# A change to a kernel

A Trainium2 kernel in raw Bass. Each change is traced through the code before it is run; then its result is given, and at the end why.

## The inputs

From the reference program:

~~~python
D_MODEL = 1024
BATCH = 1
SEQ = 512
DEPTH = 2
N_BRANCHES = 4
BRANCH_WIDTH = D_MODEL // 4
HEAD_DIM = 64
N_HEADS = BRANCH_WIDTH // HEAD_DIM
HGRN_CHUNK = 64
IDX_HEADS = 8
IDX_DIM = 32
TOPK_MAX = 256
Q_BLOCK = 128
ROPE_THETA = 10000.0
RWKV_W_LORA = 32
RWKV_A_LORA = 32
RWKV_V_LORA = 32
RWKV_G_LORA = 64
RWKV_COLS = 3 * BRANCH_WIDTH + RWKV_W_LORA + RWKV_A_LORA + RWKV_G_LORA
D_FF = 4 * D_MODEL
NORM_EPS = 1e-6
RWKV_GN_EPS = 64e-5
MASK_VALUE = -1e30
COL_SIZES = (
    BRANCH_WIDTH, BRANCH_WIDTH, BRANCH_WIDTH, BRANCH_WIDTH,
    BRANCH_WIDTH, BRANCH_WIDTH, BRANCH_WIDTH,
    IDX_HEADS * IDX_DIM, IDX_DIM, IDX_HEADS,
    RWKV_COLS,
    BRANCH_WIDTH, BRANCH_WIDTH, BRANCH_WIDTH, N_HEADS,
    N_BRANCHES * D_MODEL,
)
IN_COLS = sum(COL_SIZES)
kernel_name = 'hybrid_gated_hgrn2_dsa_rwkv7_fox'
F32 = jnp.float32
_drawn_inputs = setup_inputs
def setup_inputs(seed: int = 0) -> dict:
    key = jax.random.key(seed)
    ks = jax.random.split(key, 32)
    W = BRANCH_WIDTH
    def nrm(k, shape, scale):
        return scale * jax.random.normal(k, shape, F32)
    def gain(k, n):
        return 1.0 + nrm(k, (DEPTH, n), 0.02)
    return {
        'x': nrm(ks[0], (BATCH, SEQ, D_MODEL), 1.0),
        'norm_mix_pre': gain(ks[1], D_MODEL),
        'norm_mix_post': gain(ks[2], D_MODEL),
        'norm_mlp_pre': gain(ks[3], D_MODEL),
        'norm_mlp_post': gain(ks[4], D_MODEL),
        'w_in': nrm(ks[5], (DEPTH, D_MODEL, IN_COLS), D_MODEL ** -0.5),
        'w_branch': nrm(ks[6], (DEPTH, N_BRANCHES, W, D_MODEL), W ** -0.5),
        'w_out': nrm(ks[7], (DEPTH, D_MODEL, D_MODEL), D_MODEL ** -0.5),
        'hgrn_lb_logits': nrm(ks[8], (DEPTH, W), 1.0),
        'hgrn_norm_w': gain(ks[9], HEAD_DIM),
        'fox_f_bias': 2.0 + nrm(ks[10], (DEPTH, N_HEADS), 0.5),
        'rwkv_mu': jax.random.uniform(ks[11], (DEPTH, RWKV_COLS), F32),
        'rwkv_w0': -3.0 + nrm(ks[12], (DEPTH, W), 1.0),
        'rwkv_w2': nrm(ks[13], (DEPTH, RWKV_W_LORA, W), 0.5 * RWKV_W_LORA ** -0.5),
        'rwkv_a0': nrm(ks[14], (DEPTH, W), 0.5),
        'rwkv_a2': nrm(ks[15], (DEPTH, RWKV_A_LORA, W), RWKV_A_LORA ** -0.5),
        'rwkv_g2': nrm(ks[16], (DEPTH, RWKV_G_LORA, W), RWKV_G_LORA ** -0.5),
        'rwkv_k_k': 0.85 + nrm(ks[17], (DEPTH, W), 0.05),
        'rwkv_k_a': 1.0 + nrm(ks[18], (DEPTH, W), 0.05),
        'rwkv_r_k': nrm(ks[19], (DEPTH, N_HEADS, HEAD_DIM), 0.1),
        'rwkv_ln_w': gain(ks[20], W),
        'rwkv_ln_b': nrm(ks[21], (DEPTH, W), 0.02),
        'rwkv_v0': nrm(ks[22], (DEPTH - 1, W), 0.5),
        'rwkv_v1': nrm(ks[23], (DEPTH - 1, W, RWKV_V_LORA), W ** -0.5),
        'rwkv_v2': nrm(ks[24], (DEPTH - 1, RWKV_V_LORA, W), RWKV_V_LORA ** -0.5),
        'w_up': nrm(ks[25], (DEPTH, D_MODEL, D_FF), D_MODEL ** -0.5),
        'w_down': nrm(ks[26], (DEPTH, D_FF, D_MODEL), D_FF ** -0.5),
    }
def setup_inputs(seed=0):
    import zlib
    import numpy as np
    out = dict(_drawn_inputs(seed))
    spreads = {}
    factors = {'norm_mlp_pre': 2.72,
     'norm_mlp_post': 2.907,
     'hgrn_norm_w': 13.517,
     'rwkv_ln_w': 19.107,
     'rwkv_ln_b': 18.539,
     'norm_mix_post': 2.749,
     'fox_f_bias': 5.521,
     'rwkv_r_k': 4.058}
    for name, (base, spread) in spreads.items():
        noise = np.random.default_rng([zlib.crc32(name.encode()), seed]).standard_normal(out[name].shape)
        drawn = base * np.exp(spread * noise) if base else spread * noise
        out[name] = jnp.asarray(drawn.astype(out[name].dtype))
    for name, factor in factors.items():
        out[name] = (out[name] * factor).astype(out[name].dtype)
    return out
~~~

## The kernel

This version passes the check below. Parts that the changes do not touch are left out, as marked.

~~~python
import numpy as np
import concourse.bass as bass
from concourse import mybir
from contextlib import ExitStack
LAYERS, T, D = 2, 512, 1024
P = 128
KT = D // P
W = D // 4
HD = 64
H = W // HD
NT = T // P
FT = W // P
IH, IDIM, TOPK = 8, 32, min(256, T // 4)
DFF = 4 * D
QUARTERS = 4
EPS, GN_EPS = 1e-6, 64e-5
NEG = -8e30
TAKEN = -3e38
CH = KT * P
CHM = CH + FT * P
A_Q, A_F, A_I, A_G = 0, 256, 512, 768
B_Q, B_K, B_V, B_IQ, B_IK, B_IW = 1024, 1280, 1536, 1792, 2048, 2080
C_R, C_K, C_V, C_L = 2088, 2344, 2600, 2856
D_Q, D_K, D_V, D_F, GATE = 2984, 3240, 3496, 3752, 3756
SM_IK, SM_F, SM_IW = 0, 32, 64
PROJ_A = (("aq", "fm", 2), ("af", "fm", 2), ("ai", "tm", 2), ("ag", "fm", 2))
PROJ_B = (("bs", "fm", 1), ("bq", "fm", 2), ("bk", "fm", 2), ("biq", "fm", 2), ("bv", "tm", 2))
PROJ_C = (("cr", "fm", 2), ("ck", "fm", 2), ("cv", "fm", 2), ("cl", "fm", 1))
PROJ_D = (("dq", "fm", 2), ("dk", "fm", 2), ("dv", "tm", 2))
DENSE = []
# ... lines 31 to 39 left out
INDEX = {(n, i): k for k, (n, i, _, _) in enumerate(DENSE)}
TAKEN_BY = {e: [sum(x[3] == e for x in DENSE[:k + 1]) for k in range(MLP0)] for e in ("act", "dve")}
ACT0, DVE0 = TAKEN_BY["act"][-1], TAKEN_BY["dve"][-1]
CHUNK_OF = [sum(not x[0].startswith("branch") for x in DENSE[:k + 1]) - 1 for k in range(MLP0)]
LAST_OF_CHUNK = {c: k for k, c in enumerate(CHUNK_OF)}
MLP_CHUNK0 = CHUNK_OF[-1] + 1
CHUNKS = MLP_CHUNK0 + 16 * QUARTERS
NA, NB, NC, ND = (sum(n for _, _, n in x) for x in (PROJ_A, PROJ_B, PROJ_C, PROJ_D))
RUNS = (("proj", 0, 0, NA + NB + NC), ("merge", 0, NA + NB + NC, 2 * KT), ("proj", NA + NB + NC, NA + NB + NC + 2 * KT, ND),
# ... lines 49 to 51 left out
for name, _, _, _ in DENSE:
    _n += FT if name.startswith("branch") else KT
    END.append(_n)
def schedule():
    reach, taken, gated = {}, {}, {}
    at = 0
    def place(key, steps, limit):
        nonlocal at
        at = max(at, min(at + steps, END[INDEX[limit]]))
        reach[key], taken[key], gated[key] = at, at - TAKE_LAG, at - GATE_LAG
    def all_of(key, last):
        nonlocal at
        end = END[INDEX[last]]
        at = max(at, end)
        reach[key], taken[key], gated[key] = at, max(end, at - TAKE_LAG), max(end, at - GATE_LAG)
    all_of("A", ("ag", 1))
    for lv in range(8):
        place(("a_level", lv), FILL["a_level"][lv], ("cl", 0))
    for c in range(NT + 1):
        place(("a_keys", c), FILL["a_keys"], ("cl", 0))
    for c in range(NT):
        place(("a_chunk", c), FILL["a_chunk"], ("cl", 0))
    for i in range(2):
        place(("a_norm", i), FILL["a_norm"], ("cl", 0))
    all_of("B", ("bv", 1))
    for r in range(7):
        place(("b_rope", r), FILL["b_rope"], ("branch0", KT - 1))
    for i in range(3 * IH):
        place(("b_ix", i), FILL["b_ix"], ("branch0", KT - 1))
    for r in range(TOPK // 8):
        place(("b_topk", r), FILL["b_topk"], ("branch0", KT - 1))
    for i in range(16):
        for n in range(2):
            place(("b_att", i, n), FILL["b_att"][n], ("branch0", KT - 1))
    all_of("C", ("cl", 0))
    for i in range(4):
        place(("c_prep", i), FILL["c_prep"][i], ("branch1", KT - 1))
    for c in range(NT):
        place(("c_mask", c), FILL["c_mask"], ("dk", 1))
        for lv in range(1, 7):
            for n in range(2):
                place(("c_level", c, lv, n), FILL["c_level"][n], ("dk", 1))
        for i in range(3):
            place(("c_out", c, i), FILL["c_out"][i], ("dk", 1))
    for i in range(2):
        place(("c_norm", i), FILL["c_norm"], ("dv", 1))
    all_of("D", ("dv", 1))
    for i in range(2):
        place(("d_prep", i), FILL["d_prep"], ("branch2", KT - 1))
    for i in range(16):
        for n in range(2):
            place(("d_att", i, n), FILL["d_att"][n], ("branch2", KT - 1))
    all_of("rest", ("out", KT - 1))
    return reach, taken, gated
TAKE_LAG, GATE_LAG = 4, 8
FILL = {"a_level": (8, 8, 8, 8, 8, 8, 8, 8), "a_keys": 2, "a_chunk": 2, "a_norm": 4, "b_rope": 2, "b_ix": 1, "b_topk": 5,
        "b_att": (1, 1), "c_prep": (4, 4, 4, 20), "c_mask": 3, "c_level": (1, 1), "c_out": (2, 2, 2), "c_norm": 4,
        "d_prep": 4, "d_att": (2, 2)}
REACH, TAKEN_TO, GATED_TO = schedule()
PC, _n = {}, 0
for name, n in (("pre", 8), ("post", 8), ("mpre", 8), ("mpost", 8), ("hgw", 1), ("lb0", 2), ("lb1", 2),
                ("foxb", 1), ("mu", 7), ("w0", 2), ("a0", 2), ("kk", 2), ("ka", 2), ("rk", 2), ("lnw", 2),
                ("lnb", 2), ("v0", 2), ("flag", 1)):
    PC[name] = _n
    _n += n
NPAR = _n
PAR = NPAR + 256 + 64 + 256
# ... lines 119 to 123 left out
NCON = _n
LEVELS = [2 ** i for i in range(7)]
def constants():
# ... lines 127 to 132 left out
    def rot(dim):
        half, r = dim // 2, j % dim
        return np.where((r < half) & (i == j + half), -1.0, 0.0) + np.where((r >= half) & (i == j - half), 1.0, 0.0)
# ... lines 136 to 148 left out
    m = np.zeros((P, 2, len(LEVELS), P), np.float32)
    for k, n in enumerate(LEVELS):
        same = i // (2 * n) == j // (2 * n)
        m[:, 0, k] = same & (i % (2 * n) < n) & (j % (2 * n) >= n)
        m[:, 1, k] = m[:, 0, k].T
    rope = np.zeros((P, 4, T), np.float32)
    for k, dim in enumerate((HD, IDIM)):
        inv = (1.0 / (np.float32(10000.0) ** (np.arange(0, dim, 2, dtype=np.float32) / np.float32(dim)))).astype(np.float32)
        ang = np.arange(T, dtype=np.float32)[None, :] * inv[:, None]
        rope[:, 2 * k] = np.tile(np.cos(ang), (2 * P // dim, 1))
        rope[:, 2 * k + 1] = np.tile(np.sin(ang), (2 * P // dim, 1))
    return c, m.reshape(P, -1), rope.reshape(P, -1)
class Signal:
    def __init__(self, handle, name, per_layer):
        self.handle, self.name, self.per_layer, self.count = handle, name, per_layer, 0
    def at(self, layer, k):
        return self.handle, layer * self.per_layer + k
    def up(self, times=1):
        self.count += times
        return self.handle, 1
def trunk_kernel(nc, x_in, wproj, wmerge, wrest, par_in, con_in, mask_in, rope_in, out):
    f32, f32r, u8 = mybir.dt.float32, mybir.dt.float32r, mybir.dt.uint8
    ALU, ACT, AX = mybir.AluOpType, mybir.ActivationFunctionType, mybir.AxisListType
    nc.disable_value_cache = True
    MUL, ADD, SUB = ALU.mult, ALU.add, ALU.subtract
    ctx = ExitStack()
    with ctx:
        def sb(name, shape, dt=f32):
            return ctx.enter_context(nc.sbuf_tensor(name, shape, dt))
        signals = []
        def signal(name, per_layer):
            signals.append(Signal(ctx.enter_context(nc.semaphore(name)), name, per_layer))
            return signals[-1]
# ... lines 182 to 187 left out
        slab = sb("slab", [P, 20, FT * T])
# ... lines 189 to 204 left out
        ps = [ctx.enter_context(nc.psum_tensor(f"bank{i}", [P, 512], f32)) for i in range(8)]
        def S(i, half=None):
            v = slab[:, i, :].rearrange("p (t n) -> p t n", t=FT)
            return v if half is None else v[:, half, :]
        def C(name, lo=0, hi=P, n=P):
            return con[lo:hi, CC[name]:CC[name] + n]
        def pcol(name, i=0, lo=0, hi=P):
            return par[lo:hi, PC[name] + i:PC[name] + i + 1]
        def heads(ap):
            return ap.rearrange("p (h t) -> p h t", h=H)
        def over_heads(ap):
            return ap[:, None, :].to_broadcast([P, H, P])
        def halves(ap, n, half):
            return ap.rearrange("p (b two n) -> p b two n", two=2, n=n)[:, :, half, :]
        def packed(ap, n):
            return ap.rearrange("p (b n) -> p b n", n=n)
        def level_half(side, k, n, half):
            m = (side * len(LEVELS) + k) * P
            v = halves(msk[:, m:m + P], n, half)
            return v[:, None, :, :].to_broadcast([P, H, P // (2 * n), n])
        def level(side, k):
            m = (side * len(LEVELS) + k) * P
            return over_heads(msk[:, m:m + P])
        def half(i):
            return slab[:, i // 2, (i % 2) * T:(i % 2 + 1) * T]
# ... lines 230 to 234 left out
        once = ctx.enter_context(nc.semaphore("tables_loaded"))
        x_loaded = ctx.enter_context(nc.semaphore("x_loaded"))
        masks_ready = ctx.enter_context(nc.semaphore("masks_ready"))
        cleared = ctx.enter_context(nc.semaphore("buffers_cleared"))
        carrier = ctx.enter_context(nc.semaphore("wait_carrier"))
        stored = ctx.enter_context(nc.semaphore("out_stored"))
        rope_in_ = signal("rope_loaded", 16)
        w_arrived = [ctx.enter_context(nc.semaphore(f"weights_arrived_{s}")) for s in range(2)]
        par_loaded = signal("params_loaded", 16)
        x_tiles = signal("x_updated", 2 * KT)
        dense_done = signal("dense_done", MLP0 + 16 * QUARTERS)
        w_hi_done = signal("weights_hi_ready", CHUNKS)
        w_split = signal("weights_split", CHUNKS)
        act_took = signal("act_took_dense", ACT0 + 8 * QUARTERS)
        dve_took = signal("dve_took_dense", DVE0 + 8 * QUARTERS)
        dve_step = signal("dve_step", 246)
        act_step = signal("act_step", 8)
        squared = signal("squared", 4 * KT)
        sumsq = signal("sum_of_squares", 4 * KT)
        var_ready = signal("variance_ready", 4)
        rstd_done = signal("rstd_by_exp", 4)
        h_raw = signal("h_ready", 2 * KT)
        h_hi = signal("h_hi_ready", 2 * KT)
        h_ready = signal("h_split", 2 * KT)
        a_prep = signal("a_gate_logit_ready", 1)
        a_ln = signal("a_log_gate_ready", 1)
# ... lines 261 to 290 left out
        at_tr = signal("probs_transposed", 32)
        at_pt = signal("probs_taken", 32)
        at_pv = signal("attention_ready", 2 * NT)
        at_o = signal("attention_taken", 2 * NT)
        d_abs = signal("d_forget_logit_ready", 1)
        d_ln = signal("d_softplus_ready", 1)
        d_c = signal("d_cumulated", 1)
        d_bc = signal("d_cumulated_broadcast", H)
        d_bcu = signal("d_broadcast_taken", H)
        c_mix = signal("c_shifted", 1)
        c_act = signal("c_lora_hidden_ready", 1)
        c_lw = signal("c_lora_out_ready", 4)
        c_sg = signal("c_lora_out_taken", 4)
        c_g = signal("c_gate_ready", 2)
        c_vh = signal("c_value_hidden_ready", 1)
        c_vhc = signal("c_value_hidden_copied", 1)
        c_vg = signal("c_value_gate_ready", 2)
        c_vgs = signal("c_value_gate_taken", 2)
        c_sq = signal("c_squares_ready", 4)
# ... lines 310 to 342 left out
        acc0 = signal("acc_cleared", 1)
        u_ready = signal("hidden_ready", 4 + 8 * QUARTERS)
        block = ctx.enter_context(nc.Block())
        ONCE = 16 * 2
        @block.sync
        def _(sp):
            sp.dma_start(con[:, :], con_in).then_inc(once, 16)
            NM = 2 * len(LEVELS) * P
# ... lines 351 to 367 left out
        def _(pe):
# ... lines 369 to 371 left out
            with pe.Fori(0, LAYERS) as L:
                step = [0]
                def product3(o_, stat, mov, first, last):
                    mm(o_, stat[0], mov[0], start=first, stop=False)
                    mm(o_, stat[0], mov[1], start=False, stop=False)
                    return mm(o_, stat[1], mov[0], start=False, stop=last)
                def weights(c, off, k):
                    w0 = off + k * P
                    return [w[:, c % 2, w0:w0 + P] for w in wsp]
                def begin(d):
                    name, i, _, _ = DENSE[d]
                    n = int(name[-1]) if name.startswith("branch") else None
                    if n is None:
                        pe.wait_ge(*w_split.at(L, CHUNK_OF[d] + 3))
                    elif i == 0:
                        pe.wait_ge(*(y_ready.at(L, n // 2 + 1) if n % 2 == 0 else at_o.at(L, (n // 2 + 1) * NT)))
                    if name == "out" and i == 0:
                        pe.wait_ge(*m_split.at(L, KT))
                    if d >= 4:
                        taker = DENSE[d - 4][3]
                        pe.wait_ge(*{"act": act_took, "dve": dve_took}[taker].at(L, TAKEN_BY[taker][d - 4]))
                def dense(place_):
                    for s_ in range(step[0], REACH[place_]):
                        d = sum(e <= s_ for e in END)
                        name, i, kind, _ = DENSE[d]
                        k = s_ - (END[d - 1] if d else 0)
                        if k == 0:
                            begin(d)
                        o_ = ps[(BANK0 + d) % 4]
                        if kind == "tm":
                            tt, first_k = k // 2, k % 2 * (KT // 2)
                            for k_ in range(first_k, first_k + KT // 2):
                                ins = product3(o_[:, tt * P:(tt + 1) * P], [h[:, k_, tt * P:(tt + 1) * P] for h in hn],
                                               weights(CHUNK_OF[d], 0, k_), k_ == 0, k_ == KT - 1)
                        elif name.startswith("branch"):
                            ins = product3(o_[:, :], weights(CHUNK_OF[d], CH, k), [v[:, int(name[-1]) % 2, k, :] for v in y],
                                           k == 0, k == FT - 1)
                        else:
                            ins = product3(o_[:, :], weights(CHUNK_OF[d], 0, k),
                                           [v[:, k, :] for v in (u if name == "out" else hn)], k == 0, k == KT - 1)
                        if s_ + 1 == END[d]:
                            ins.then_inc(*dense_done.up())
                            if name == "out" and i:
                                norm_sum(1, i - 1)
                    step[0] = REACH[place_]
                def norm_sum(j, m):
                    pe.wait_ge(*squared.at(L, j * KT + m + 1))
                    mm(ps[4][:, :], C("ones"), tmp[:, m % 2, :], start=m == 0, stop=m == KT - 1).then_inc(*sumsq.up())
                def norm_sums(j):
                    for m in range(KT):
                        norm_sum(j, m)
                def attention(which, q, k, v, pt):
                    base = 16 * which
                    def logits(i):
                        b, h = divmod(i, H)
                        lo = (h % 2) * HD
                        n = (b + 1) * P
                        if i >= 2:
                            pe.wait_ge(*at_mx.at(L, base + i - 1))
                        last = which == 0
                        ins = mm(ps[4 + i % 2][:, 0:n], q[lo:lo + HD, h // 2, b * P:(b + 1) * P],
                                 k[lo:lo + HD, h // 2, 0:n], start=True, stop=last)
                        if not last:
                            ins = mm(ps[4 + i % 2][:, b * P:n], C("ident"), C("cneg"), start=False, stop=True)
                        ins.then_inc(*at_lg.up())
                    def outputs(i):
                        b, h = divmod(i, H)
                        pe.wait_ge(*at_pt.at(L, base + i + 1))
                        if h == 0 and (b >= 2 or which):
                            pe.wait_ge(*at_o.at(L, which * NT + b - 1))
                        lo, o0 = (h % 2) * HD, b % 2 * 256 + h // 2 * P
                        for j in range(b + 1):
                            ins = mm(ps[7][lo:lo + HD, o0:o0 + P], v[:, j, h * HD:(h + 1) * HD],
                                     S(pt + i % 4 // 2, i % 2)[:, j * P:(j + 1) * P], start=j == 0, stop=j == b)
                        if h == H - 1:
                            ins.then_inc(*at_pv.up())
                    logits(0)
                    logits(1)
                    for i in range(16):
                        if i + 2 < 16:
                            logits(i + 2)
                        dense(("bd"[which] + "_att", i, 0))
                        pe.wait_ge(*at_p.at(L, base + i + 1))
                        if i:
                            pe.wait_ge(*at_pt.at(L, base + i))
                        for j in range(i // H + 1):
                            ins = pe.transpose(ps[6][:, j * P:(j + 1) * P], S(6 + i % 4 // 2, i % 2)[:, j * P:(j + 1) * P],
                                               C("ident"))
                        ins.then_inc(*at_tr.up())
                        if i:
                            outputs(i - 1)
                        dense(("bd"[which] + "_att", i, 1))
                    outputs(15)
                norm_sums(0)
                pe.wait_ge(*h_ready.at(L, KT))
                pe.wait_ge(*par_loaded.at(L, 16))
                dense("A")
                E, k_ = S(5), S(1)
                for lv in range(8):
                    dense(("a_level", lv))
                    pe.wait_ge(*a_ops.at(L, lv + 1))
                    for b in range(4):
                        lo = (b % 2) * HD
                        if lv:
                            pe.wait_ge(*a_sc_used.at(L, (lv - 1) * NT + b + 1))
                        for i in range(4):
                            c, t = 2 * (b // 2) + i // 2, i % 2
                            cs = slice(c * P, (c + 1) * P)
                            if lv == 0:
                                ins = mm(ps[4 + b][:, i * P:(i + 1) * P], k_[lo:lo + HD, t, cs], S(0)[lo:lo + HD, t, cs],
                                         start=True, stop=True)
                            else:
                                n = LEVELS[lv - 1]
                                ins = mm(packed(ps[4 + b][:, i * HD:(i + 1) * HD], n), E[lo:lo + HD, t, cs],
# ... lines 486 to 489 left out
                for c in range(NT):
                    if c == 0:
                        pe.wait_ge(*a_sc_used.at(L, 8 * NT))
                    else:
                        pe.wait_ge(*a_tr_used.at(L, c))
                    for t in range(FT):
# ... lines 496 to 498 left out
                AT = [slab[:, 16 + c // 2, (c % 2) * T:(c % 2 + 1) * T] for c in range(NT)]
# ... lines 500 to 529 left out
                ins.then_inc(*b_iwt.up())
                for r, (src, t, con_name) in enumerate(((8, 0, "roth"), (8, 1, "roth"), (9, 0, "roth"), (9, 1, "roth"),
                                                        (11, 0, "roti"), (11, 1, "roti"))):
                    if r >= 2:
# ... lines 534 to 548 left out
                           S(2, 1)[lo:lo + IDIM, 0:(b + 1) * P], start=True, stop=True).then_inc(*b_ix.up())
                        n_ix += 1
                        dense(("b_ix", n_ix - 1))
                pe.wait_ge(*b_relu.at(L, n_ix))
                pe.wait_ge(*b_iwc.at(L, 1))
                dense(("b_topk", TOPK // 8 - 1))
                attention(0, S(8), S(9), slab[:, 10, :].rearrange("p (c n) -> p c n", c=NT), 0)
                dense("C")
                pe.wait_ge(*at_o.at(L, NT))
                pe.wait_ge(*c_act.at(L, 1))
                i_ = 0
                for lo, hi in ((0, 32), (32, 64)):
                    for t in range(FT):
                        mm(ps[4 + i_ % 4][:, :], lora[lo:hi, t * P:(t + 1) * P], S(15, 0)[lo:hi, :], start=True, stop=True)\
                            .then_inc(*c_lw.up())
                        i_ += 1
                dense(("c_prep", 0))
                pe.wait_ge(*c_sg.at(L, 4))
                for t in range(FT):
                    ins = mm(ps[6][0:32, :], v1w[:, t, :], S(14, t), start=t == 0, stop=t == 1)
                ins.then_inc(*c_vh.up())
                dense(("c_prep", 1))
                pe.wait_ge(*c_vhc.at(L, 1))
                for t in range(FT):
                    mm(ps[4 + t][:, :], v2w[:, t * P:(t + 1) * P], S(11, 0)[0:32, :], start=True, stop=True)\
                        .then_inc(*c_vg.up())
                for t in range(FT):
                    pe.wait_ge(*c_sq.at(L, t + 1))
                    mm(ps[6 + t][:, :], C("blk"), S(5, t), start=True, stop=True).then_inc(*c_ss.up())
                dense(("c_prep", 2))
                for t in range(FT):
                    pe.wait_ge(*c_vgs.at(L, 2))
                    pe.wait_ge(*c_sq.at(L, 3 + t))
                    mm(ps[4 + t][:, :], C("blk"), S(0, t), start=True, stop=True).then_inc(*c_ss.up())
                dense(("c_prep", 3))
                pe.wait_ge(*c_til.at(L, 1))
                n_tr = 0
# ... lines 586 to 596 left out
                RT, AA, KK, BB = S(6), S(7), S(8), S(5)
                tm = [slab[:, i, :].rearrange("p (c n) -> p c n", c=NT) for i in (1, 2, 4)]
                LTm, MTm, RBm, RKm, X_, XT_, R_, *PPs = c_halves
                for c in range(NT):
                    cs = slice(c * P, (c + 1) * P)
                    for i, ops in enumerate((((BB, AA), (KK, AA)), ((BB, AA), (KK, AA)), ((BB, RT), (KK, RT)),
                                             ((BB, RT), (KK, RT)), ((AA, BB),), ((AA, BB),))):
                        lo = (i % 2) * HD
# ... lines 605 to 607 left out
                        if i >= 4:
                            pe.wait_ge(*c_mu.at(L, 6 * c + i - 3))
                        for m, (a_, b_) in enumerate(ops):
                            for t in range(FT):
                                ins = mm(ps[4 + i % 4][:, (m * 2 + t) * P:(m * 2 + t + 1) * P], a_[lo:lo + HD, t, cs],
                                         b_[lo:lo + HD, t, cs], start=True, stop=True)
                        ins.then_inc(*c_m.up())
                    dense(("c_mask", c))
                    pe.wait_ge(*c_mu.at(L, 6 * c + 6))
                    pe.wait_ge(*c_x1.at(L, c + 1))
                    for lv in range(1, 7):
# ... lines 619 to 627 left out
                        PP = PPs[lv % 2]
# ... lines 629 to 651 left out
                    ins.then_inc(*c_u.up())
                    dense(("c_out", c, 1))
                    pe.wait_ge(*c_uu.at(L, c + 1))
                    pe.sem_inc(carrier, 1)
                    U_ = R_[:, 256:512]
# ... lines 657 to 668 left out
                    ins.then_inc(*c_s.up())
                    dense(("c_out", c, 2))
                pe.wait_ge(*c_yu.at(L, NT))
                pe.wait_ge(*c_st.at(L, NT + 1))
                for t in range(FT):
                    mm(ps[4 + t][:, :], C("blk"), S(3, t), start=True, stop=True).then_inc(*c_mean.up())
                dense(("c_norm", 0))
                for t in range(FT):
                    pe.wait_ge(*c_csq.at(L, t + 1))
                    if t == 0:
                        pe.wait_ge(*c_st.at(L, NT + 1))
                    mm(ps[6 + t][:, :], C("blk"), S(5, t), start=True, stop=True).then_inc(*c_var.up())
                dense(("c_norm", 1))
                for t in range(FT):
                    pe.wait_ge(*c_cen.at(L, 1))
# ... lines 684 to 690 left out
                    mm(ps[4 + h][:, :], con[SM_F:SM_F + H, CC["sel"] + h:CC["sel"] + h + 1].to_broadcast([H, P]),
                       S(13, 1)[SM_F:SM_F + H, :], start=True, stop=True).then_inc(*d_bc.up())
                dense(("d_prep", 1))
                pe.wait_ge(*d_bcu.at(L, H))
                pe.wait_ge(*act_took.at(L, TAKEN_BY["act"][INDEX[("dv", 1)]]))
                attention(1, S(10), S(11), slab[:, 12, :].rearrange("p (c n) -> p c n", c=NT), 8)
                dense("rest")
                norm_sum(1, KT - 1)
                norm_sums(2)
                pe.wait_ge(*h_ready.at(L, 2 * KT))
                pe.sem_inc(carrier, 1)
                with pe.Fori(0, QUARTERS) as q:
                    for j in range(16):
                        up = j < 8
                        pe.wait_ge(*w_split.at(L, q * 16 + (MLP_CHUNK0 + j + 3)))
                        if j < 4:
                            pe.wait_ge(*dve_took.at(L, q * 8 + (DVE0 - 8 + j + 5)))
                        elif j < 12:
                            pe.wait_ge(*act_took.at(L, q * 8 + (ACT0 + j - 3)))
                        else:
                            pe.wait_ge(*dve_took.at(L, q * 8 + (DVE0 + j - 11)))
                        if j == 8:
                            pe.wait_ge(*u_ready.at(L, q * 8 + 12))
                        for k in range(KT):
                            ins = product3(ps[j % 4][:, :], weights(j, 0, k), [v[:, k, :] for v in (hn if up else u)],
                                           k == 0, k == KT - 1)
                        ins.then_inc(*dense_done.up(QUARTERS))
                norm_sums(3)
        @block.scalar
        def _(act):
            fn = act.activation
            def link(ins, sig=act_step):
                ins.then_inc(*sig.up())
                act.wait_ge(*sig.at(L, sig.count))
# ... lines 725 to 727 left out
            with act.Fori(0, LAYERS) as L:
                def hi_part(c):
                    act.wait_ge(w_arrived[c % 2], L * (8 * CHUNKS) + 16 * (c // 2 + 1))
                    if c >= 2:
                        act.wait_ge(*dense_done.at(L, LAST_OF_CHUNK[c - 2] + 1))
                    size = CHM if DENSE[LAST_OF_CHUNK[c]][0].startswith("branch") else CH
                    fn(wsp[0][:, c % 2, 0:size], wsl[:, c % 2, 0:size], ACT.Copy).then_inc(*w_hi_done.up())
                def copy(o_, scale=1.0):
                    return lambda b_: fn(o_, b_, ACT.Copy, scale=scale)
                def tokens(slab_i, i):
                    return lambda b_: fn(slab[:, slab_i, :].rearrange("p (c n) -> p c n", c=NT)[:, :, i * P:(i + 1) * P],
                                         b_.rearrange("p (c n) -> p c n", c=NT), ACT.Copy)
                def forget(i):
                    def go(b_):
                        fn(S(2, i), b_, ACT.Sigmoid)
                        return fn(S(1, i), b_, ACT.Sigmoid, scale=-1.0)
                    return go
                def out_gate(i):
                    def go(b_):
                        fn(S(3, i), b_, ACT.Copy)
                        return fn(S(19, i), b_, ACT.Sigmoid)
                    return go
                to_sbuf = {"aq": lambda i: copy(S(0, i), HD ** -0.5), "af": forget, "ai": lambda i: tokens(4, i),
# ... lines 751 to 754 left out
                           "dv": lambda i: tokens(12, i)}
                place = [0]
                def take(place_):
                    while place[0] < MLP0:
                        d = place[0]
                        name, i, _, _ = DENSE[d]
                        gate = name.startswith("gate")
# ... lines 762 to 785 left out
                def norm_hi(j):
                    for m in range(KT):
                        act.wait_ge(*h_raw.at(L, j * KT + m + 1))
                        fn(hn[0][:, m, :], tmp[:, 2 + m % 2, :], ACT.Copy).then_inc(*h_hi.up())
                def norm_rstd(j):
                    act.wait_ge(*var_ready.at(L, j + 1))
                    link(fn(rstd[:, 1, :], rstd[:, 0, :], ACT.Ln))
                    fn(rstd[:, 1, :], rstd[:, 1, :], ACT.Exp, scale=-0.5).then_inc(*rstd_done.up())
                def attention(which, pt):
                    base = 16 * which
                    def transposed(i):
                        b = i // H
                        act.wait_ge(*at_tr.at(L, base + i + 1))
                        fn(S(pt + i % 4 // 2, i % 2)[:, 0:(b + 1) * P], ps[6][:, 0:(b + 1) * P], ACT.Copy)\
                            .then_inc(*at_pt.up())
                        take(("bd"[which] + "_att", i, 1))
                    for i in range(16):
                        b, h = divmod(i, H)
                        n = (b + 1) * P
                        buf = S(6 + i % 4 // 2, i % 2)
                        act.wait_ge(*at_mx.at(L, base + i + 1))
                        fn(buf[:, 0:n], buf[:, 0:n], ACT.Exp, scale=-1.0, bias=col[:, 1, i % 4:i % 4 + 1],
                           accum_out=col[:, 2, i % 4:i % 4 + 1]).then_inc(*at_ex.up())
                        if i:
                            transposed(i - 1)
                        if i % H == 1 and i > 1:
                            attn_out(which, i // H - 1)
                    transposed(15)
                    attn_out(which, NT - 1)
                def attn_out(which, b):
                    act.wait_ge(*at_pv.at(L, which * NT + b + 1))
                    if b == 0 and which:
                        act.wait_ge(*dense_done.at(L, INDEX[("branch1", KT - 1)] + 1))
                    fn(y[0][:, 1, :, b * P:(b + 1) * P], ps[7][:, b % 2 * 256:b % 2 * 256 + 256].rearrange("p (t n) -> p t n", t=FT),
                       ACT.Copy).then_inc(*y_hi.up())
# ... lines 821 to 836 left out
                E = slab[:, 5, :]
# ... lines 838 to 884 left out
                take("C")
                act.wait_ge(*c_mix.at(L, 1))
                fn(S(15, 0)[0:32, :], S(15, 0)[0:32, :], ACT.Tanh)
                fn(S(15, 0)[64:128, :], S(15, 0)[64:128, :], ACT.Sigmoid).then_inc(*c_act.up())
# ... lines 889 to 918 left out
                X_, XT_, R_ = c_halves[4:7]
# ... lines 920 to 968 left out
                with act.Fori(0, QUARTERS) as q:
                    for j in range(16):
# ... lines 971 to 974 left out
                        if 2 <= j < 10:
                            m = j - 2
                            act.wait_ge(*u_ready.at(L, q * KT + m + 1))
                            fn(tmp[:, m % 4, :], ps[m % 4][:, :], ACT.Relu).then_inc(*act_took.up(QUARTERS))
                for m in range(KT):
# ... lines 980 to 990 left out
                def carry_wait():
                    pool.sem_inc(carrier, 1)
                def lo_part(c):
                    pool.wait_ge(*w_hi_done.at(L, c + 1))
                    size = CHM if DENSE[LAST_OF_CHUNK[c]][0].startswith("branch") else CH
                    raw, (hi, lo) = wsl[:, c % 2, 0:size], (w[:, c % 2, 0:size] for w in wsp)
                    pool.tensor_tensor(lo, raw, hi.bitcast(f32), SUB).then_inc(*w_split.up())
# ... lines 998 to 1022 left out
        def _(dve):
            tt, ts, stt = dve.tensor_tensor, dve.tensor_scalar, dve.scalar_tensor_tensor
            def link(ins, sig=dve_step):
                ins.then_inc(*sig.up())
                dve.wait_ge(*sig.at(L, sig.count))
# ... lines 1028 to 1030 left out
            NM = 2 * len(LEVELS) * P
# ... lines 1032 to 1034 left out
            with dve.Fori(0, LAYERS) as L:
                def carry_wait():
                    dve.sem_inc(carrier, 1)
                def norm_var(j):
                    dve.wait_ge(*sumsq.at(L, (j + 1) * KT))
                    ts(rstd[:, 0, :], ps[4][:, :], 1.0 / D, EPS, MUL, ADD).then_inc(*var_ready.up())
                    dve.wait_ge(*rstd_done.at(L, j + 1))
                def norm_h(j, gain):
                    norm_var(j)
                    for m in range(KT):
                        n_ = j // 2 * KT + m
                        if m >= 2:
                            dve.wait_ge(*h_ready.at(L, n_ - 1))
                        stt(tmp[:, 2 + m % 2, :], x[:, m, :], pcol(gain, m), rstd[:, 1, :], MUL, MUL).then_inc(*h_raw.up())
                        if m:
                            norm_lo(n_ - 1)
                    norm_lo(n_)
                def norm_lo(n_):
                    m = n_ % KT
                    dve.wait_ge(*h_hi.at(L, n_ + 1))
                    tt(hn[1][:, m, :], tmp[:, 2 + m % 2, :], hn[0][:, m, :].bitcast(f32), SUB).then_inc(*h_ready.up())
                def residual(j, src, gain):
                    norm_var(j)
                    for m in range(KT):
                        link(stt(src[:, m, :], src[:, m, :], pcol(gain, m), rstd[:, 1, :], MUL, MUL))
                        tt(x[:, m, :], x[:, m, :], src[:, m, :], ADD).then_inc(*x_tiles.up())
                def split(src, hi, lo, sig):
                    link(dve.tensor_copy(hi, src))
                    tt(lo, src, hi.bitcast(f32), SUB).then_inc(*sig.up())
                place = [0]
                def gated(place_):
                    while place[0] < MLP0 and END[place[0]] <= GATED_TO[place_]:
                        d = place[0]
                        if DENSE[d][3] == "dve":
                            g_ = TAKEN_BY["dve"][d]
                            dve.wait_ge(*dense_done.at(L, d + 1))
                            dve.wait_ge(*act_took.at(L, TAKEN_BY["act"][d]))
                            if g_ > 2:
                                dve.wait_ge(*merged.at(L, g_ - 2))
                            tt(tmp[:, 2 + (g_ - 1) % 2, :], ps[(BANK0 + d) % 4][:, :], tmp[:, g_ % 2, :], MUL)\
                                .then_inc(*product.up())
                        place[0] += 1
                def blocks(ap, n):
                    return ap.rearrange("p (b two n) -> p b two n", two=2, n=n)
# ... lines 1079 to 1104 left out
                AT = [slab[:, 16 + c // 2, (c % 2) * T:(c % 2 + 1) * T] for c in range(NT)]
                def exponents(n):
                    bb, ee = blocks(b_, n), blocks(E, n)
                    nb = FT * T // (2 * n)
                    beta = bb[:, :, 0, n - 1:n].to_broadcast([P, nb, n])
                    tt(ee[:, :, 0, :], beta, bb[:, :, 0, :], SUB)
                    tt(ee[:, :, 1, :], bb[:, :, 1, :], beta, SUB).then_inc(*a_diff.up())
# ... lines 1112 to 1169 left out
                def scores(b):
                    return S(4 + (b - 1) // 2, (b - 1) % 2)[:, 0:(b + 1) * P]
# ... lines 1172 to 1205 left out
                def softmax(which, bias):
                    base = 16 * which
                    def out_lo(b):
                        dve.wait_ge(*y_hi.at(L, which * NT + b + 1))
                        tb = slice(b * P, (b + 1) * P)
                        tt(y[1][:, 1, :, tb], ps[7][:, b % 2 * 256:b % 2 * 256 + 256].rearrange("p (t n) -> p t n", t=FT),
                           y[0][:, 1, :, tb].bitcast(f32), SUB).then_inc(*at_o.up())
                    def probs(i):
                        n = (i // H + 1) * P
                        buf = S(6 + i % 4 // 2, i % 2)[:, 0:n]
                        dve.wait_ge(*at_ex.at(L, base + i + 1))
                        link(dve.reciprocal(col[:, 6, i % 4:i % 4 + 1], col[:, 2, i % 4:i % 4 + 1]))
                        ts(buf, buf, col[:, 6, i % 4:i % 4 + 1], None, MUL).then_inc(*at_p.up())
                    for i in range(16):
                        b, h = divmod(i, H)
                        n = (b + 1) * P
                        buf = S(6 + i % 4 // 2, i % 2)[:, 0:n]
                        dve.wait_ge(*at_lg.at(L, base + i + 1))
                        if i >= 4:
                            dve.wait_ge(*at_tr.at(L, base + i - 3))
                        carry_wait()
                        dve.tensor_tensor_reduce(out=buf, in0=ps[4 + i % 2][:, 0:n], in1=bias(b, h, n), scale=-HD ** -0.5,
                                                 scalar=3e38, op0=ADD, op1=ALU.min, accum_out=col[:, 1, i % 4:i % 4 + 1])\
                            .then_inc(*at_mx.up())
                        if i:
                            probs(i - 1)
                            gated(("bd"[which] + "_att", i - 1, 1))
                        if i % H == 1 and i > 1:
                            out_lo(i // H - 1)
                    probs(15)
                    gated(("bd"[which] + "_att", 15, 1))
                    out_lo(NT - 1)
                softmax(0, lambda b, h, n: C("cneg") if b == 0 else scores(b))
                gated("C")
                dve.wait_ge(*act_took.at(L, TAKEN_BY["act"][INDEX[("cl", 0)]]))
                for i, (s_, n_) in enumerate(((12, 2), (13, 2), (14, 2), (15, 1))):
                    src = S(s_)[:, 0:n_, :]
                    dd = S(0)[:, 0:n_, :]
                    tt(dd[:, :, 1:T], src[:, :, 0:T - 1], src[:, :, 1:T], SUB)
                    link(ts(dd[:, :, 0:1], src[:, :, 0:1], -1.0, None, MUL))
                    for t in range(n_):
                        ins = stt(src[:, t, :], dd[:, t, :], pcol("mu", 2 * i + t), src[:, t, :], MUL, ADD)
                    link(ins, c_mix if i == 3 else dve_step)
                for t in range(FT):
                    ins = ts(S(4, t), S(13, t), pcol("kk", t), None, MUL)
                link(ins)
                for t in range(FT):
                    tt(S(5, t), S(4, t), S(4, t), MUL).then_inc(*c_sq.up())
                gated(("c_prep", 0))
                dve.wait_ge(*c_sg.at(L, 4))
                link(ts(slab[:, 2, :], slab[:, 2, :], -float(np.exp(-0.5)), None, MUL))
                for t in range(FT):
# ... lines 1258 to 1264 left out
                for t in range(FT):
                    stt(S(0, t), S(12, t), pcol("rk", t), S(13, t), MUL, MUL).then_inc(*c_sq.up())
                gated(("c_prep", 1))
                dve.wait_ge(*c_vgs.at(L, 2))
                link(tt(slab[:, 7, :], v1st[:, :, :].rearrange("p t n -> p (t n)"), slab[:, 14, :], SUB))
# ... lines 1270 to 1286 left out
                link(tt(fac4[:, :, 0:NT - 1], fac4[:, :, 0:NT - 1], mid4[:, :, 1:NT], ADD), c_ex)
                gated(("c_prep", 2))
                dve.wait_ge(*c_ss.at(L, 4))
                for t in range(FT):
# ... lines 1291 to 1299 left out
                link(dve.memset(st[:, :, :], 0.0), c_st)
                gated(("c_prep", 3))
                LTm, MTm, RBm, RKm, X_, XT_, R_, *PPs = c_halves
                dve.wait_ge(*c_tru.at(L, 6))
                link(dve.tensor_copy(heads(PPs[1]), over_heads(C("ident"))))
                for c in range(NT):
                    def by_parity(ap, par):
                        return ap.rearrange("p (t two n) -> p t two n", two=2, n=P)[:, :, par, :]
# ... lines 1308 to 1386 left out
                with dve.Fori(0, QUARTERS) as q:
                    for m in range(KT):
                        r_ = tmp[:, m % 4, :]
                        dve.wait_ge(*act_took.at(L, q * KT + (ACT0 + m + 1)))
                        def chained(ins, sig=dve_step):
                            per_quarter = 8 * 2 if sig is dve_step else 8
                            base_ = sig.count
                            ins.then_inc(*sig.up())
                            dve.wait_ge(*sig.at(L, q * per_quarter + base_ + 1))
                        chained(tt(r_, r_, r_, MUL))
                        chained(dve.tensor_copy(u[0][:, m, :], r_))
                        tt(u[1][:, m, :], r_, u[0][:, m, :].bitcast(f32), SUB).then_inc(*u_ready.up(QUARTERS))
                    for m in range(KT):
                        dve.wait_ge(*dense_done.at(L, q * 16 + (MLP0 + 8 + m + 1)))
# ... lines 1401 to 1408 left out
    def chunk(w):
        return w.reshape(-1, P, w.shape[1]).transpose(1, 0, 2).reshape(P, -1)
# ... lines 1411 to 1435 left out
        def put(name, v):
            v = v.reshape(-1, P).T
            par[l, :, PC[name]:PC[name] + v.shape[1]] = v
# ... lines 1439 to 1455 left out
def kernel(**inputs):
# ... lines 1457 to 1465 left out
    args = [nc.dram_tensor(k, v.shape, mybir.dt.from_np(v.dtype), kind="ExternalInput").ap() for k, v in arrays.items()]
    args.append(nc.dram_tensor("out", (P, KT * T), mybir.dt.float32, kind="ExternalOutput").ap())
# ... lines 1468 to 1472 left out
~~~

## The check

Each version is built for the chip and then run in the instruction-level simulator with its race detector on. The run must end, and the outputs must be finite and agree with the reference within bounds. A version can fail by a data race, a semaphore race, a deadlock, NaN or inf, wrong values, a read of memory that it has not written, or a refusal by the build. The simulator fills memory that was never written with NaN and refuses most reads of bytes that still belong to an earlier tile. The race detector takes semaphore waits and drains, with what follows from them, as order. Queue order serves between TensorE's matmuls and transposes, except in the row-tile case below; on another engine it does not order a compute instruction's write after an earlier compute instruction's read, whatever the distance. It also counts as data races, when nothing orders them, two engines on one PSUM bank and 32-partition quadrant, reads included; two matmuls from different row tiles of one tiling mode into one bank and quadrant; and two Pool instructions in which different Q7 cores both read or both write the same 16 partitions, the cores being counted from each operand's start partition. A wait on an engine's compute instruction covers its earlier compute instructions. Most reads of SBUF or PSUM bytes last written under another tensor's name are refused, padding included.

## Change 1, to the kernel above

~~~diff
--- before.py
+++ after.py
@@ -397,6 +397,8 @@
                         k = s_ - (END[d - 1] if d else 0)
                         if k == 0:
                             begin(d)
+                        if d == 0:
+                            pe.wait_ge(*h_ready.at(L, k + 1))
                         o_ = ps[(BANK0 + d) % 4]
                         if kind == "tm":
                             tt, first_k = k // 2, k % 2 * (KT // 2)
@@ -463,7 +465,6 @@
                         dense(("bd"[which] + "_att", i, 1))
                     outputs(15)
                 norm_sums(0)
-                pe.wait_ge(*h_ready.at(L, KT))
                 pe.wait_ge(*par_loaded.at(L, 16))
                 dense("A")
                 E, k_ = S(5), S(1)
@@ -697,7 +698,6 @@
                 dense("rest")
                 norm_sum(1, KT - 1)
                 norm_sums(2)
-                pe.wait_ge(*h_ready.at(L, 2 * KT))
                 pe.sem_inc(carrier, 1)
                 with pe.Fori(0, QUARTERS) as q:
                     for j in range(16):
@@ -709,9 +709,11 @@
                             pe.wait_ge(*act_took.at(L, q * 8 + (ACT0 + j - 3)))
                         else:
                             pe.wait_ge(*dve_took.at(L, q * 8 + (DVE0 + j - 11)))
-                        if j == 8:
-                            pe.wait_ge(*u_ready.at(L, q * 8 + 12))
                         for k in range(KT):
+                            if j == 0:
+                                pe.wait_ge(*h_ready.at(L, KT + k + 1))
+                            if j == 8:
+                                pe.wait_ge(*u_ready.at(L, q * 8 + (4 + k + 1)))
                             ins = product3(ps[j % 4][:, :], weights(j, 0, k), [v[:, k, :] for v in (hn if up else u)],
                                            k == 0, k == KT - 1)
                         ins.then_inc(*dense_done.up(QUARTERS))
@@ -1238,9 +1240,9 @@
                 softmax(0, lambda b, h, n: C("cneg") if b == 0 else scores(b))
                 gated("C")
                 dve.wait_ge(*act_took.at(L, TAKEN_BY["act"][INDEX[("cl", 0)]]))
-                for i, (s_, n_) in enumerate(((12, 2), (13, 2), (14, 2), (15, 1))):
+                for i, (s_, n_) in ((3, (15, 1)), (1, (13, 2)), (2, (14, 2)), (0, (12, 2))):
                     src = S(s_)[:, 0:n_, :]
-                    dd = S(0)[:, 0:n_, :]
+                    dd = S(i % 2)[:, 0:n_, :]
                     tt(dd[:, :, 1:T], src[:, :, 0:T - 1], src[:, :, 1:T], SUB)
                     link(ts(dd[:, :, 0:1], src[:, :, 0:1], -1.0, None, MUL))
                     for t in range(n_):
~~~

### Trace

1. The hunks, in order.
 - (a) `dense`: for `d == 0`, a wait `h_ready` k+1 before each step's matmuls, which read `hn[:, k]`.
 - (b) The wait `h_ready` KT after `norm_sums(0)` goes.
 - (c) The wait `h_ready` 2*KT after `norm_sums(2)` goes.
 - (d) MLP loop: j == 0 waits `h_ready` KT+k+1 per k; j == 8 waits `u_ready` q*8+4+k+1 per k, in place of q*8+12 once.
 - (e) DVE token-shift loop: order 3, 1, 2, 0 in place of 0, 1, 2, 3; scratch `dd` is S(i % 2) in place of S(0). Buffers S(12) to S(15), S(0), S(1); semaphores `c_mix`, `dve_step`.

2. Hunks (a) and (b): is each `hn` tile written before it is read? Dense 0 is `("aq", "fm", 2)`, tile 0, so it takes the fm arm, where step k reads `hn` tile k alone. `norm_lo` raises `h_ready` once per tile in order, after waiting for `h_hi` n_+1, so both halves of tile k are written at count k+1. Trips: k=0 waits for 1, k=3 for 4, k=7 for 8. After k=7 the queue has waited for all eight, and d=1 onward follows on the same queue. `dense("A")` runs to END of `("ag", 1)`, step 64, so every step of d=0 lies there.

3. Does the earlier start endanger a buffer? While PE reads tile 0, ACT and DVE write later tiles, which are disjoint bytes. Bank 4 is read by `norm_var(0)`; the next PE write there is in `a_level` 0, after the wait for 8. Banks 0 to 3 held the previous layer's MLP results, but `h_ready` 1 follows the new variance, which follows DVE's final residual and hence its takes. No cycle arises either: DVE's own `h_ready` waits in `norm_h` look to its own increments, and PE's sums precede the new waits.

4. Hunks (c) and (d), first matmul group. At q=0, j=0, tile k waits for 8+k+1, from 9 to 16, which `norm_h` with n_ = KT+m supplies. For q=1 to 3 the value 16 is already reached, so the waits pass. Tiles j=1 to 7 follow j=0's k=7 wait. The bank 4 sums of `norm_sums(2)` are read by `norm_var`, and PE next writes bank 4 in `norm_sums(3)`, long after. This hunk's first half holds.

5. The `u_ready` offset: why 4+k+1? The semaphore has 4 + 8*QUARTERS per layer, and ACT waits q*KT+m+1 before reusing `tmp[:, m % 4, :]`, which matches four increments ahead of the real ones. Tile k of quarter q is then count q*8+4+k+1: k=0 gives 5, k=4 gives 9, k=7 gives 12, the old value. DVE's rewrite of `u` in the next quarter follows `act_took`, which follows that quarter's up products, queued behind the j=8 to 15 reads. Matmuls complete in program order per the Trainium skill's page on TensorE, so the rewrite is safe.

6. Hunk (e), DVE alone. Trip i=3 uses S(1) half 0 and S(15, 0); i=1 uses S(1) and S(13); i=2 uses S(0) and S(14); i=0 uses S(0) and S(12). Each trip ends with `link(ins, ...)`, whose wait covers earlier DVE instructions, so a reused `dd` is free. The inner `link(ts(...))` covers the preceding `tt`. Counts: `c_mix` goes up once, `dve_step` the same number as before (three inner-final plus four), so no total moves.

7. Is S(1) free on entry? `attention(0, ..., 0)` has pt = 0, so ACT writes transposed probabilities into S(0) and S(1), and PE reads them in `outputs`. `softmax(0)` ends with `out_lo(3)`, which waits `y_hi` 4, behind `at_pv` on the last matmul of `outputs(15)`. Those uses of S(1) are finished, as for S(0).

8. What did `c_mix` cover before? At trip i=3 in last place, its increment followed the mixing of S(12), S(13) and S(14). Now it goes up after S(15) only. `link(ins, c_mix if i == 3 else dve_step)` leaves the other three on `dve_step`, on which no printed PE or ACT line waits. Which consumers leaned on it?

9. ACT waits `c_mix` 1, then writes S(15, 0), raising `c_act`. S(15) is mixed, so this is fine. PE waits `c_act` 1 and reads S(15, 0) for four `c_lw` products: fine. PE then runs `dense(("c_prep", 0))`, waits `c_sg` 4, and issues `mm(ps[6][0:32, :], v1w[:, t, :], S(14, t), ...)`. That reads S(14), which DVE's trip i=2 rewrites in place by `stt(src[:, t, :], ...)`.

10. Does some other wait order that read behind trip i=2? `c_sq` is waited for only after this matmul, before `C("blk"), S(5, t)`. In `dense(("c_prep", 0))` the schedule has moved from 272 to 276: A ends at 64, the A work takes it to 154, B's rope and index to 192, topk to the limit 272 at the end of branch 0. So only one new tile begins, d=40. Its `begin` waits for the taker of d=36. If that is `dve`, `gated("C")` reaches 264, past d=36, and `gated("C")` runs before the shift loop. So that wait says nothing of trip i=2.

11. Does `c_sg` carry it? Its producers are in the left-out ACT lines; from print, ACT's chain is `c_mix`, `c_act`, `c_lw`, `c_sg`. The printed DVE signals raised between trip i=2 and `gated(("c_prep", 0))` are `dve_step` and `c_sq`. An unseen ACT wait on `c_sq` would close the gap; nothing printed has it. `w_split` goes through ACT and Pool, partly unseen too, but its printed inputs, `w_hi_done`, `w_arrived` and `dense_done`, do not involve the shift.

12. A further exposure: ACT's `c_lw` results now land while DVE still uses S(0) and S(1) as scratch. One target is slab 2, from DVE's later scaling; the others are unseen, so no finding rests on them.

13. Weighing: the `h_ready` and `u_ready` changes hold. The moved `c_mix` leaves PE's read of S(14) unordered against DVE's in-place write of S(14); even if the timing gives right values, the detector counts accesses that no semaphore orders. Both operands were written earlier by ACT, so no NaN or unwritten read comes first, and no wait lacks its increment. A data race on S(14) is expected, first in layer 0.

Verdict before the run: it fails with a data race (chance of passing: 8 in 100).

### Result

The version failed with a data race.

~~~text
RaceCondition: Single-core race (core 0)
READ(slab) without proper synchronization with prior op WRITE(slab) which is DVE instruction #344, but this READ is only synchronized with DVE instructions through #337.
Prior Instruction I-13364 : DVE TensorScalarPtr wait:S[dve_step]>=R[DVE_tmp_13361] out=[dt.float32@slab_set+14336:[[20480, 128], [1, 512]]] in=[dt.float32@slab_set:[[20480, 128], [1, 512]], dt.float32@par_set+42:[[638, 128], [1, 1]], dt.float32@slab_set+14336:[[20480, 128], [1, 512]]] op0=AluOpType.mult reverse0=False op1=AluOpType.add reverse1=False apply_transpose=False is_tensor_scalar_addr=False is_scalar_tensor_tensor=True is_tensor_tensor_scan=False negate_second_output=False 
Current Instruction I-2962 :  PE Matmult wait:S[c_lora_out_taken]>=R[PE_tmp_2959] out=[dt.float32@bank6_set:[[512, 32], [1, 512]]] in=[dt.float32@slab_set+14336:[[20480, 128], [1, 512]], dt.float32@par_set+318:[[638, 128], [1, 32]]] start_tensor_calc=True stop_tensor_calc=False tile_size=(128, 32) tile_position=(0, 0) 
~~~

## Trying a fix

Steps 8 to 11 found this fault. DVE #344 is trip i=2's `stt` on S(14, 0); PE's `v1w` matmul, behind `c_lora_out_taken`, knows DVE only to #337, trip i=3's `c_mix`. ACT needs the whole shift behind it before raising `c_sg`, which also covers its left-out work.

~~~diff
--- before.py
+++ after.py
@@ -889,4 +889,5 @@
                 fn(S(15, 0)[0:32, :], S(15, 0)[0:32, :], ACT.Tanh)
                 fn(S(15, 0)[64:128, :], S(15, 0)[64:128, :], ACT.Sigmoid).then_inc(*c_act.up())
+                act.wait_ge(*c_sq.at(L, 1))
                 for i_ in range(4):
                     t = i_ % 2
~~~

`c_sq` 1 follows all four trips on DVE, and DVE waits for nothing from ACT between `c_mix` and it, so no cycle arises. ACT's `c_sg` then carries the shift to PE's S(14) read, and ACT's later writes follow the scratch use of S(0) and S(1). `c_act` and the four `c_lw` products stay early, and no count moves. The remaining risk is the MLP waits, which the first run never reached, and left-out users of `c_mix`. Chance of passing: 88 in 100.

The patched version passed the check.

The pass bears out that `c_sq` 1 on ACT, carried by `c_sg`, orders the S(14) read; the patched version was not run on a chip. That `c_sg` is raised behind the new wait rested on left-out ACT lines. It cures the race with more order than that read needs, giving up ACT's overlap with the remaining trips after `c_act`. A PE wait for `c_sq` 1 before the `v1w` matmul is narrower, but untested, and it would not order ACT's left-out writes after DVE's scratch use of S(0) and S(1).

## Why change 1 failed

The deciding rule, in the check, is that semaphore waits and drains, with what follows from them, order two engines; the Trainium skill's architecture page likewise says that engines synchronize only through semaphores. In the starting kernel i=3 came last, so its `c_mix` covered all four trips for whatever followed it, PE's read included. A chip has the same hazard; whether its timing would spoil values was not run.

The trace in hindsight. The verdict was right, by the true cause; steps 8 to 11 decided it. One clause of step 13 is false: it says that ACT wrote both operands of the read, but the message places `v1w` at `par_set+318`, which is NPAR (62) plus 256, in the parameter buffer whose load `par_loaded` counts. The verdict does not rest on it.

Recounted: the schedule does go 64, 154, 192, 272, 276, and `gated("C")` reaches 264, with d=40 the only new tile. The `h_ready` counts 9 to 16 and `u_ready` counts 5 to 12 also hold, and these waits passed unchanged in the patched version.

Step 11 left open an unseen ACT wait on `c_sq`. The message shows that none reached the read, and the patch adds just that wait. Step 12's doubt is not settled for the failing version: the patched version keeps S(0) and S(1) as scratch, but whatever ACT does after the new wait follows that use.

To carry over. When a loop whose last trip raises a semaphore is reordered, list every reader and writer on another engine of each trip's buffers, scratch included, and check which trips its wait now covers, following indirect chains such as `c_mix` through `c_sg`.
